# A change to a kernel

A Trainium2 kernel in raw Bass. Each change is traced through the code before it is run; then its result is given, and at the end why.

## The inputs

From the reference program:

~~~python
D_MODEL = 1024
BATCH = 1
SEQ = 512
DEPTH = 2
N_MIXERS = 2
PLE_DIM = 256
ATT_HEADS = 16
ATT_HEAD_DIM = 64
ATT_WIDTH = ATT_HEADS * ATT_HEAD_DIM
QUERY_BLOCK = 128
REC_HEADS = 8
REC_KEY_DIM = 128
REC_VAL_DIM = 128
REC_WIDTH = REC_HEADS * REC_KEY_DIM
REC_VWIDTH = REC_HEADS * REC_VAL_DIM
CHUNK = 64
N_ATT_LAYERS = (DEPTH + 1) // 2
N_REC_LAYERS = DEPTH // 2
EPS = 1e-6
DEPTH_2 = 1
GRID_W = 64
F32 = jnp.float32
HY_WIDTH = D_MODEL // 4
NA_HEAD_DIM = 64
NA_WIDTH = D_MODEL // 2
NA_HEADS = NA_WIDTH // NA_HEAD_DIM
POOL_WIDTH = D_MODEL // 4
POOL_WINDOWS = (2, 4, 8, 16)
POOL_GROUPS = len(POOL_WINDOWS)
POOL_GROUP_DIM = POOL_WIDTH // POOL_GROUPS
IN_WIDTH = 3 * HY_WIDTH + 3 * NA_WIDTH + POOL_WIDTH
SHORT_CONV = 3
FILTER_EMB = 33
FILTER_BANDS = (FILTER_EMB - 1) // 2
FILTER_HIDDEN = 64
DECAY_FAST = 0.3
DECAY_SLOW = 1.5
DECAY_TARGET = 1e-2
NA_KH_MAX = 8
NA_KW = 16
N_EXPERTS = 16
EC_CAPACITY = 2
EXPERT_FF = 2 * D_MODEL
_drawn_inputs = setup_inputs
def setup_inputs(seed=0):
    out = dict(first_inputs(seed))
    for name, value in second_inputs(seed + 1).items():
        if name != "x":
            out[name + "_2"] = value
    return out
def setup_inputs(seed=0):
    import zlib
    import numpy as np
    out = dict(_drawn_inputs(seed))
    spreads = {}
    factors = {'norm1_g_2': 3.758,
     'hy_short_b_2': 5.734,
     'hy_f_b1_2': 7.269,
     'hy_f_b2_2': 6.978,
     'hy_f_freq_2': 8.0,
     'na_rpb_2': 8.0,
     'mix_norm_g_2': 5.281,
     'norm2_g_2': 6.831,
     'final_g_2': 2.952}
    for name, (base, spread) in spreads.items():
        noise = np.random.default_rng([zlib.crc32(name.encode()), seed]).standard_normal(out[name].shape)
        drawn = base * np.exp(spread * noise) if base else spread * noise
        out[name] = __import__('jax').numpy.asarray(drawn.astype(out[name].dtype))
    for name, factor in factors.items():
        out[name] = (out[name] * factor).astype(out[name].dtype)
    return out
~~~

## The kernel

This version passes the check below. Parts that the changes do not touch are left out, as marked.

~~~python
from contextlib import ExitStack
import numpy as np
import concourse.bass as bass
from concourse import mybir
F32 = mybir.dt.float32
I32 = mybir.dt.int32
ALU = mybir.AluOpType
ACT = mybir.ActivationFunctionType
AX = mybir.AxisListType.X
P = 128
T = 512
TT = T // P
D = 1024
KT = D // P
EPS = 1e-6
AH, AD = 16, 64
RH = 8
LEVELS = 7
NH = 8
GW = 64
# ... lines 21 to 27 left out
NEG = -1.0e30
# ... lines 29 to 33 left out
    ident = np.eye(P, dtype=np.float32)
# ... lines 35 to 37 left out
    reset = np.ones((P, T), np.float32)
    reset[:, ::P] = 0.0
    cols = np.arange(GW)
# ... lines 41 to 48 left out
    for level in range(LEVELS):
        half = 1 << level
# ... lines 51 to 73 left out
class Ledger:
# ... lines 75 to 84 left out
    def bank(self, name):
        return self.banks[self.index[name] % len(self.banks)]
    def nth(self, name):
        return self.index[name] + 1
    def drained(self, name):
        return self.drain_sem[self.reader[name]], self.rank[name]
    def reused(self, name):
        return self.index[name] >= len(self.banks)
    def freed(self, name):
# ... lines 94 to 99 stand in the diff
        yield (*name, 1), second
    def pre(n, i):
        yield from rows(("u", n, i), "dve", "dve")
    def tail(layer, follow):
# ... lines 104 to 132 left out
    for m in range(KT + 1):
# ... lines 134 to 144 left out
        if m >= 1:
            yield ("o0", m - 1), "dve"
# ... lines 147 to 168 stand in the diff
        yield ("hy", m), "act"
# ... lines 170 to 212 left out
    for half in range(2):
# ... lines 214 to 227 left out
        for half in range(2):
            yield ("add", NE - 1, i, half), "dve"
def two_blocks(nc, a, out):
    ctx = ExitStack()
    with ctx:
        def sb(name, cols, dt=F32, rows=P):
            return ctx.enter_context(nc.sbuf_tensor(name, [rows, cols], dt))
        def sem(name):
            return ctx.enter_context(nc.semaphore(name))
        arena = sb("arena", 49152)
        def cut(off, *dims, rows=P):
            n = int(np.prod(dims))
            v = arena[0:rows, off:off + n]
            if len(dims) == 2:
                return v.rearrange("p (a b) -> p a b", a=dims[0])
            if len(dims) == 3:
                return v.rearrange("p (a b c) -> p a b c", a=dims[0], b=dims[1])
            return v
        H = cut(0, TT, D)
        UT0, UT = cut(28672, KT, T), cut(12288, KT, T)
# ... lines 248 to 256 left out
        mixT = [cut(36864, KT, T), cut(16384, KT, T)]
        hT2 = cut(28672, KT, T)
        gate_rows = [cut(40960 + 1024 * n, 2, T) for n in range(2)]
        y_rows = cut(43008, 2, T)
# ... lines 261 to 274 stand in the diff
        v2 = cut(36864, TT, T)
        mix = cut(38912, TT, D)
# ... lines 277 to 301 left out
        ident, causal, reset = tab[:, 0:P], tab[:, P:P + T], tab[:, P + T:P + 2 * T]
# ... lines 303 to 305 left out
        cols = sb("cols", 90)
        gain_u = [cols[:, 0:8], cols[:, 8:16], cols[:, 16:24], cols[:, 24:32]]
        gain_mix = cols[:, 32:40]
# ... lines 309 to 314 stand in the diff
        nmx = small[:, 32:40]
        rs = small[:, 40:48]
        rinv = small[:, 48:52]
        lw = [small[:, 52 + 8 * n:60 + 8 * n] for n in range(5)]
        eb1 = small[:, 92:96]
# ... lines 320 to 323 left out
        mean, root = small[:, 240:252], small[:, 252:264]
        minus_half = small[:, 264:265]
        tile_ss, tile_mean, tile_rstd, tile_tmp = [small[:, c:c + 12] for c in (272, 160, 172, 184)]
        wfl = sb("wfl", KT * AH)
        w_small = wfl[:, :].rearrange("p (k n) -> p k n", k=KT)
# ... lines 329 to 335 stand in the diff
        fwork2 = [cut(45056 + T * n, T, rows=64) for n in range(4)]
        zc, fwout = cut(47104, T, rows=33), cut(47616, T, rows=64)
        banks = [ctx.enter_context(nc.psum_tensor(f"bank{n}", [P, T], F32)) for n in range(8)]
        filled, by_act, by_dve = sem("filled"), sem("drained_act"), sem("drained_dve")
        led = Ledger(list(psum_jobs()), banks, by_act, by_dve)
        nth, drained = led.nth, led.drained
# ... lines 342 to 347 left out
        misc = sem("misc_loaded")
        squares = sem("squares_summed")
        scaled = sem("rows_scaled")
        mean_ready, root_out = sem("mean_square_ready"), sem("root_ready")
        slabs = {}
        def slab(name, src, kt, n, at, after):
            slabs[name] = (src, kt, n, at, after, sem("_".join(str(x) for x in ("loaded", *name))))
        def w_cols(w, c0, n):
            return w[:, c0:c0 + n].rearrange("(k p) n -> p k n", p=P)
        def half_slabs(tag, w, places, after, c0=0):
            for s in range(2):
                slab((*tag, s), w_cols(w, c0 + 512 * s, 512), KT, 512, places[s], after[s])
        wa, wr, wi = a["att_w_in"], a["rec_w_in"], a["w_in_2"]
        p_cols = lambda layer: a["ple_w_proj"][layer].rearrange("(k p) n -> p k n", p=P)
        half_slabs(("v0",), wa, (4096, 8192), (None, None), 2 * D)
        for s in range(4):
            if s == 2:
                half_slabs(("out", 0), a["att_w_out"], (4096, 8192), (("v0", 3, 1),) * 2)
            for n, (tag, c0) in enumerate((("q0", 0), ("k0", D), ("g0", 3 * D))):
                slab((tag, s), w_cols(wa, c0 + 256 * s, 256), KT, 256, 12288 + 6144 * (s % 2) + 2048 * n,
# ... lines 368 to 387 stand in the diff
            _, kt, n, at, _, loaded = slabs[name]
            pe.wait_ge(loaded, 16)
            return cut(at, kt, n)
# ... lines 391 to 408 left out
        scores_in, probs_in = sem("scores_shifted"), sem("probs_ready")
# ... lines 410 to 418 stand in the diff
        sin_in, sin_out = sem("sine_in"), sem("sine_out")
# ... lines 420 to 429 left out
        def _(sp):
# ... lines 431 to 453 left out
            for n in range(12 * NE):
# ... lines 455 to 466 left out
                shape, src = expert_slab(n)
# ... lines 468 to 473 left out
        def _(pool):
            roots = [0]
            def tile_root(c):
                roots[0] += 1
                pool.wait_ge(mean_set, roots[0])
                pool.tensor_tensor(tile_rstd[:, c:c + 1], tile_mean[:, c:c + 1], minus_half, ALU.pow).then_inc(root_set, 1)
# ... lines 480 to 483 left out
            pool.memset(minus_half, -0.5).then_inc(half_set, 1)
# ... lines 485 to 487 left out
            pool.dma_start(w_small, w_cols(wa, 4 * D, AH)).then_inc(forget_loaded, 16)
            pool.dma_start(bf[0:AH, :], a["att_b_f"]).then_inc(forget_loaded, 16)
            pool.dma_start(tab[:, P:], a["table"][:, P:]).then_inc(tab_loaded, 16)
            pool.dma_start(maskt[:, :], a["masks"]).then_inc(misc, 16)
# ... lines 492 to 498 stand in the diff
            for dst0, src0, n in ((64, 0, R), (0, 0, 64), (64 + R, 0, 64)):
# ... lines 500 to 506 left out
            for g in range(4):
                r0 = 64 * (g % 2)
                pool.dma_start(poolw[r0:r0 + 64, P * (g // 2) + r0:P * (g // 2) + r0 + 64],
                               a["pool_w_2"][g]).then_inc(poolw_loaded, 16)
            def load_row(src):
                pool.dma_start(row[:, :], src.partition_broadcast(P)).then_inc(dma_row, 16)
# ... lines 513 to 523 left out
            load_p(0)
# ... lines 525 to 555 stand in the diff
            pool.memset(hy[:, :, 0:1], 0.0).then_inc(hy_edges, 1)
            pool.memset(hy[:, :, T + 1:T + 2], 0.0).then_inc(hy_edges, 1)
            for n in range(4):
                pool.dma_start(dft[n], a["dft"][n].rearrange("(k p) n -> p k n", p=P)).then_inc(dft_loaded, 16)
            pool.dma_start(w_small, a["w_router_2"].rearrange("(k p) n -> p k n", p=P)).then_inc(router_loaded, 16)
            pool.wait_ge(filled, nth(("u", 2, 3, 1)))
            pool.dma_start(zc, a["filter_z"]).then_inc(zc_loaded, 16)
            pool.dma_start(fwout, a["hy_f_wout_2"]).then_inc(zc_loaded, 16)
# ... lines 564 to 570 left out
            for h in range(NH):
                if h >= 2:
                    pool.wait_ge(*drained(("s2", h - 2, 0)))
                for par in range(2):
                    src = bass.AP(a["rpb_padded"].tensor,
# ... lines 576 to 583 left out
        def _(pe):
            def job_bank(name):
                if led.reused(name):
                    pe.wait_ge(*led.freed(name))
                return led.bank(name)
            def tile_transposes(tag, i, src):
                for half in range(2):
                    bank = job_bank((*tag, i, half))
                    for k in range(4):
                        c = P * (4 * half + k)
                        mm = pe.transpose(bank[:, P * k:P * k + P], src[:, c:c + P], ident)
                    mm.then_inc(filled, 1)
            def tile_done(tag, i):
                for half in range(2):
                    pe.wait_ge(*drained((*tag, i, half)))
            def channel_major(tag, m, w, c, xT):
                bank = job_bank((tag, m))
# ... lines 601 to 609 stand in the diff
            def projection_cm(tag, slabs_, groups, xT):
                for m in range(groups):
# ... lines 612 to 628 stand in the diff
                    tile_transposes(("h", layer), i, H[:, i, :])
# ... lines 630 to 634 left out
                    tile_rows(("gate", layer), ("gate", layer), hT2, i)
# ... lines 636 to 661 left out
            def head_scores(m, n):
                h = 2 * m + n
                for i in range(TT):
                    bank = job_bank(("s0", h, i))
                    pe.matmul(bank[:, 0:P * (i + 1)], q0[m % 2][:, n, P * i:P * i + P], k0[m % 2][:, n, 0:P * (i + 1)],
                              start=True, stop=True).then_inc(filled, 1)
# ... lines 668 to 685 left out
            for m in range(KT + 1):
# ... lines 687 to 692 left out
                if m < KT:
# ... lines 694 to 699 left out
                    head_scores(m, 0)
                    head_scores(m, 1)
                if m >= 1:
# ... lines 703 to 729 stand in the diff
                        mm = pe.matmul(bank[:, 64 * c:64 * c + 64], kl1[:, level, P * c:P * c + P],
# ... lines 731 to 748 stand in the diff
                                   start=True, stop=(c == 0))
                    if c:
                        pe.wait_ge(*drained(("state", h, c - 1)))
# ... lines 752 to 766 stand in the diff
            pe.matmul(bank[0:64, :], fw[0:33, 0:64], zc, start=True, stop=True).then_inc(filled, 1)
            projection_cm("hy", 2, 6, UT)
            pe.wait_ge(*led.freed(("fh2",)))
# ... lines 770 to 776 left out
            for i in range(TT):
                pe.wait_ge(*led.freed(("fh3", i)))
# ... lines 779 to 965 left out
        def _(act):
            roots = [0]
            def square_root(c=4):
                roots[0] += 1
                act.wait_ge(mean_ready, roots[0])
                act.activation(root[:, 0:c], mean[:, 0:c], ACT.Sqrt).then_inc(root_out, 1)
# ... lines 972 to 992 left out
            def copy(dst, name, src=None, scale=1.0, func=ACT.Identity):
                act.wait_ge(filled, nth(name))
                bank = led.bank(name)
                act.activation(dst, bank[:, :] if src is None else src(bank), func, scale=scale).then_inc(by_act, 1)
# ... lines 997 to 1007 left out
            def transposed(tag, i, dst):
                copy(dst[:, 0:4, P * i:P * i + P], (*tag, i, 0), src=lambda b: b[:, :].rearrange("p (k t) -> p k t", k=4))
# ... lines 1010 to 1055 left out
            for i in range(TT):
                for half in range(2):
                    copy(i1[:, i, 512 * half:512 * half + 512], ("i1", i, half))
            act.wait_ge(lb_dve, 2)
# ... lines 1060 to 1085 stand in the diff
            def chunk_exps(h):
# ... lines 1087 to 1114 stand in the diff
            def sine(n):
# ... lines 1116 to 1178 left out
        def _(dve):
            steps = [0]
            def step(ins):
                steps[0] += 1
                ins.then_inc(dve_step, 1)
                dve.wait_ge(dve_step, steps[0])
            roots = [0]
            def finish_root(c):
                roots[0] += 1
                dve.wait_ge(root_out, roots[0])
                r, m, t = rstd[:, 0:c], mean[:, 0:c], root[:, 0:c]
                step(dve.reciprocal(r, t))
                step(dve.tensor_tensor(t, r, r, ALU.mult))
                step(dve.tensor_tensor(t, t, m, ALU.mult))
                step(dve.tensor_scalar(t, t, -0.5, 1.5, ALU.mult, ALU.add))
                step(dve.tensor_tensor(r, r, t, ALU.mult))
# ... lines 1195 to 1233 left out
            def copy(dst, name, src=None):
                dve.wait_ge(filled, nth(name))
                bank = led.bank(name)
                dve.tensor_copy(dst, bank[:, :] if src is None else src(bank)).then_inc(by_dve, 1)
# ... lines 1238 to 1282 left out
                def rows(i):
                    if i >= 2:
                        dve.wait_ge(filled, nth(("u", layer + 1, i - 2, 1)))
                    pre(layer + 1, i, u_rows[i % 2])
# ... lines 1287 to 1338 left out
            for m in range(KT + 1):
                if m >= 1:
                    for n in range(2):
                        h = 2 * m - 2 + n
                        row_inverses(h, None)
                        for i in range(TT):
                            pr = cut(prob0[n] + tri[i], P * (i + 1))
                            ins = dve.tensor_scalar(pr, pr, rinv[:, i:i + 1], None, ALU.mult)
# ... lines 1347 to 1362 left out
                if m >= 1:
                    dve.wait_ge(*drained(("g0", m - 1)))
                    dve.wait_ge(filled, nth(("o0", m - 1)))
                    dve.tensor_tensor(mixT[0][:, m - 1, :], led.bank(("o0", m - 1))[:, :], g0[(m - 1) % 2], ALU.mult
                                      ).then_inc(by_dve, 1)
            tail(0, UT, gain_u[1])
            dve.tensor_tensor(lw[0], lb1, lb0, ALU.subtract).then_inc(lb_dve, 1)
            dve.wait_ge(lb_dve, 1)
            dve.scalar_tensor_tensor(lw[1], lw[0], -1.0, lw[0], ALU.mult, ALU.min).then_inc(lb_dve, 1)
            dve.wait_ge(lb_act, 2)
            dve.wait_ge(lb_dve, 2)
            step(dve.scalar_tensor_tensor(lw[4], lw[0], 0.0, lw[2], ALU.min, ALU.subtract))
# ... lines 1375 to 1404 stand in the diff
                    dve.wait_ge(filled, nth(("level", h - 2, LEVELS - 1)))
# ... lines 1406 to 1412 stand in the diff
                ins.then_inc(expo_in, 1)
# ... lines 1414 to 1433 stand in the diff
                    n = 64 // half
                    dve.wait_ge(filled, nth(("level", h, level)))
                    bank = led.bank(("level", h, level))
                    src = bank[:, 0:256].rearrange("p (c n s) -> p c n s", c=TT, n=n)
                    dst = sT.rearrange("p c (n g s) -> p c n g s", g=2, s=half)[:, :, :, 1, :]
# ... lines 1439 to 1444 stand in the diff
                    bank = led.bank(("state", h, c))
                    if c == 0:
                        dve.tensor_copy(st1[:, 0, :], bank[:, 0:P]).then_inc(by_dve, 1)
# ... lines 1448 to 1473 stand in the diff
                x, r = fwork2[0], fwork2[1]
                dve.tensor_scalar(x, bank[0:64, :], fpar[0:64, b:b + 1], fpar[0:64, 2:3], ALU.add, ALU.mult).then_inc(by_dve, 1)
# ... lines 1476 to 1578 left out
            def out_rows(i):
                for half in range(2):
                    c = slice(512 * half, 512 * half + 512)
                    dve.wait_ge(filled, nth(("out2", i, half)))
                    dve.tensor_tensor(H[:, i, c], H[:, i, c], led.bank(("out2", i, half))[:, :], ALU.add).then_inc(by_dve, 1)
# ... lines 1584 to 1644 left out
                dve.scalar_tensor_tensor(H[:, i, c], moe.bank(("add", e, i, half))[:, :], aff[:, NE * i + e:NE * i + e + 1],
                                         H[:, i, c], ALU.mult, ALU.add).then_inc(moe_dve, 1)
# ... lines 1647 to 1667 left out
            for i in range(TT):
# ... lines 1669 to 1675 stand in the diff
    import concourse.bacc as bacc
    from concourse.bass_utils import run_bass_kernel_spmd
    v = {n: np.asarray(x) for n, x in inputs.items()}
    column = lambda x: x.reshape(-1, P).T
    arrays = {n: v[n] for n in INPUTS}
# ... lines 1681 to 1688 stand in the diff
    arrays["filter_params"] = np.stack([v["hy_f_b1_2"][0], v["hy_f_b2_2"][0], v["hy_f_freq_2"][0]], axis=1)
    taps = v["hy_short_w_2"][0]
    parts = [v["norm_pre"][0], v["norm_pre"][1], v["norm1_g_2"][0], v["norm2_g_2"][0], v["mix_norm_g_2"][0],
# ... lines 1692 to 1697 stand in the diff
    given, a = {}, {}
# ... lines 1699 to 1701 left out
    a["rpb_padded"] = nc.dram_tensor("rpb_padded", (NH * RPB_ROWS * RPB_COLS + 128,), F32, kind="Internal").ap()
# ... lines 1703 to 1706 left out
~~~

## The check

Each version is built for the chip and then run in the instruction-level simulator with its race detector on. The run must end, and the outputs must be finite and agree with the reference within bounds. A version can fail by a data race, a semaphore race, a deadlock, NaN or inf, wrong values, a read of memory that it has not written, or a refusal by the build. The simulator fills memory that was never written with NaN and refuses most reads of bytes that still belong to an earlier tile.

## Change 1, to the kernel above

~~~diff
--- before.py
+++ after.py
@@ -94,6 +94,13 @@
         return self.drained(self.jobs[self.index[name] - len(self.banks)][0])
 def turn(n):
     return "act" if n % 2 == 0 else "dve"
+FIRST_HEADS = [("f1", 0), ("f1", 1), ("q1", 0), ("q1", 1), ("f1", 2), ("g1", 0), ("g1", 1)]
+def before_state(h):
+    return [("q1", h + 2)] if h + 2 < RH else [("g1", 3 if h == RH - 2 else 5)]
+def after_output(h):
+    if h + 3 < RH:
+        return [("f1", h + 3)]
+    return {RH - 3: [("g1", 2)], RH - 2: [("g1", 4)], RH - 1: [("g1", 6), ("g1", 7)]}[h]
 def psum_jobs():
     def rows(name, first, second):
         yield (*name, 0), first
@@ -147,22 +154,23 @@
         if m < KT:
             yield ("g0", m), "act"
     yield from tail(0, lambda i: rows(("i1", i), "act", "act"))
-    for h in range(RH):
-        yield ("f1", h), "dve"
-    for m in range(8):
-        yield ("q1", m), "act"
-    for i in range(TT):
-        yield from rows(("g1", i), "act", "act")
+    for tag, h in FIRST_HEADS:
+        yield (tag, h), ("dve" if tag == "f1" else "act")
     for h in range(RH):
         yield ("diag", h), "dve"
         for level in range(LEVELS):
             yield ("level", h, level), "dve"
         yield ("kw", h), "act"
+        if h >= 1:
+            yield ("t1", h - 1), "dve"
+        for tag, j in before_state(h):
+            yield (tag, j), "act"
         for c in range(TT - 1):
             yield ("state", h, c), "dve"
         yield ("o1", h), "dve"
-    for i in range(TT):
-        yield from rows(("mixed", 1, i), "act", "dve")
+        for tag, j in after_output(h):
+            yield (tag, j), ("dve" if tag == "f1" else "act")
+    yield ("t1", RH - 1), "dve"
     yield from tail(1, lambda i: [(("v2", i), "act")])
     yield ("fh1",), "dve"
     for m in range(6):
@@ -261,14 +269,15 @@
         u_rows = [cut(44032 + 1024 * n, D) for n in range(2)]
         junk = cut(46080, D)
         pT = [cut(47104, 2, T), cut(38912, 2, T)]
-        q1, k1, b1 = cut(16384, RH, T), cut(20480, RH, T), cut(24576, RH, T)
-        i1, g1 = cut(28672, TT, D), cut(32768, TT, D)
-        expo = [cut(12288, LEVELS, T), cut(36864, LEVELS, T)]
-        kl1 = cut(40448, LEVELS, T)
-        sT1 = [cut(44032, TT, P), cut(44544, TT, P)]
-        qd1, kd1 = cut(45056, T), cut(45568, T)
-        kw1, st1, oraw1, osq1 = cut(46080, 3, P), cut(46464, 3, P), cut(46848, TT, P), cut(47360, TT, P)
-        fwork = [[cut(36864 + 4096 * s + T * n, T) for n in range(7)] for s in range(2)]
+        i1 = cut(28672, TT, D)
+        q1, k1, b1 = [[cut(43008 + 1024 * n + T * s, T) for s in range(2)] for n in range(3)]
+        expo = [cut(20480 + 3584 * n, LEVELS, T) for n in range(2)]
+        kl1 = cut(8192, LEVELS, T)
+        sT1 = [cut(27648, TT, P), cut(28160, TT, P)]
+        qd1, kd1 = cut(11776, T), cut(46080, T)
+        kw1, st1 = cut(46592, 3, P), cut(46976, 3, P)
+        onorm, osq1, gate1 = cut(47360, TT, P), cut(47872, TT, P), cut(48384, T)
+        fwork = [[cut(36864 + 3072 * s + T * n, T) for n in range(6)] for s in range(2)]
         dft = [cut(16384 + 2048 * n, TT, T) for n in range(4)]
         hy = cut(24576, 6, T + 2)
         q2, k2 = cut(28672, NH, T, rows=AD), cut(32768, NH, T, rows=AD)
@@ -309,6 +318,7 @@
         hyw = [cols[:, 40 + 6 * n:46 + 6 * n] for n in range(4)]
         skip = cols[:, 64:66]
         lb0, lb1 = cols[:, 66:74], cols[:, 74:82]
+        rgain = cols[:, 82:83]
         small = sb("small", 284)
         ss, rstd = small[:, 0:12], small[:, 12:24]
         mx = small[:, 24:32]
@@ -329,7 +339,6 @@
         bf = sb("bf", 1)
         fpar = sb("fpar", 3)
         row = sb("row", D)
-        rgain = sb("rgain", P)
         pscale = sb("pscale", 256)
         poolw = sb("poolw", 2 * P)
         fw = sb("fw", 64 + 64)
@@ -368,20 +377,30 @@
                      ("g0", 2 * s - 3) if s >= 2 else None)
         half_slabs(("gate", 0), a["ple_w_gate"][0], (16384, 20480), (("g0", 7),) * 2)
         slab(("ple", 0), p_cols(0), 2, D, 24576, ("o0", 7))
-        slab(("f1", 0), w_cols(wr, D, 512), KT, 512, 32768, ("o0", 7))
+        def rec_slab(tag, pair, at, after):
+            c0 = {"q1": 0, "f1": D, "g1": 3 * D}[tag] + 256 * pair
+            slab((tag, pair), w_cols(wr, c0, 256), KT, 256, at, after)
+        rec_slab("f1", 0, 32768, ("o0", 7))
+        rec_slab("q1", 0, 34816, ("o0", 7))
         half_slabs(("i1",), wr, (4096, 8192), (("out", 0, 3, 1),) * 2, 2 * D)
-        slab(("f1", 1), w_cols(wr, D + 512, 512), KT, 512, 4096, ("i1", 3, 1))
-        slab(("q1", 0), w_cols(wr, 0, 512), KT, 512, 8192, ("i1", 3, 1))
-        slab(("q1", 1), w_cols(wr, 512, 512), KT, 512, 32768, ("f1", 3))
-        half_slabs(("g1",), wr, (4096, 8192), (("f1", 7), ("q1", 3)), 3 * D)
-        half_slabs(("out", 1), a["rec_w_out"], (4096, 8192), (("g1", 3, 1),) * 2)
+        rec_slab("f1", 1, 4096, ("i1", 3, 1))
+        rec_slab("g1", 0, 6144, ("i1", 3, 1))
+        rec_slab("q1", 1, 32768, ("f1", 1))
+        rec_slab("f1", 2, 34816, ("q1", 1))
+        rec_slab("q1", 2, 4096, ("f1", 3))
+        rec_slab("f1", 3, 6144, ("g1", 1))
+        rec_slab("q1", 3, 32768, ("q1", 3))
+        rec_slab("g1", 1, 34816, ("f1", 5))
+        rec_slab("g1", 2, 4096, ("q1", 5))
+        rec_slab("g1", 3, 6144, ("f1", 7))
+        half_slabs(("out", 1), a["rec_w_out"], (32768, 8192), (("g1", 3), ("o1", RH - 1)))
         half_slabs(("gate", 1), a["ple_w_gate"][1], (20480, 24576), (("o1", RH - 1),) * 2)
         slab(("ple", 1), p_cols(1), 2, D, 36864, ("o1", RH - 1))
-        slab(("v2", 0), w_cols(wi, 1792, 512), KT, 512, 32768, ("mixed", 1, 3, 1))
-        slab(("hy", 0), w_cols(wi, 0, 512), KT, 512, 4096, ("out", 1, 3, 1))
+        slab(("v2", 0), w_cols(wi, 1792, 512), KT, 512, 4096, ("g1", 7))
+        slab(("hy", 0), w_cols(wi, 0, 512), KT, 512, 32768, ("out", 1, 3, 1))
         slab(("hy", 1), w_cols(wi, 512, 256), KT, 256, 8192, ("out", 1, 3, 1))
         slab(("pool", 0), w_cols(wi, 2304, 256), KT, 256, 10240, ("out", 1, 3, 1))
-        slab(("q2", 0), w_cols(wi, 768, 512), KT, 512, 4096, ("hy", 3))
+        slab(("q2", 0), w_cols(wi, 768, 512), KT, 512, 4096, ("v2", 3))
         slab(("k2", 0), w_cols(wi, 1280, 512), KT, 512, 8192, ("pool", 1))
         half_slabs(("out2",), a["w_out_2"], (4096, 8192), (("q2", 3), ("k2", 3)))
         def need_slab(pe, name):
@@ -410,9 +429,10 @@
         probs_scaled = sem("probs_scaled")
         logs = sem("forget_steps")
         f_dve, f_act = sem("f1_dve"), sem("f1_act")
-        g_scaled = sem("g1_scaled")
+        head_mean, head_root, head_scaled = sem("head_mean_set"), sem("head_root_set"), sem("head_scaled")
+        gate_ready, head_gated = sem("head_gate_ready"), sem("head_gated")
         expo_in, expo_done, decayed = sem("exponents_ready"), sem("exponentials_ready"), sem("decayed_ready")
-        last_in, last_done, gated = sem("chunk_exponents_ready"), sem("chunk_exponentials_ready"), sem("o1_gated")
+        last_in, last_done = sem("chunk_exponents_ready"), sem("chunk_exponentials_ready")
         kl_zero = sem("left_zeroed")
         o_sq = sem("o1_squares")
         lb_dve, lb_act = sem("lb_dve"), sem("lb_act")
@@ -492,7 +512,6 @@
             pool.dma_start(fpar[0:64, :], a["filter_params"]).then_inc(misc, 16)
             pool.dma_start(fw[0:33, 0:64], a["hy_f_w1_2"]).then_inc(misc, 16)
             pool.dma_start(fw[0:64, 64:128], a["hy_f_w2_2"]).then_inc(misc, 16)
-            pool.dma_start(rgain[:, :], a["rec_out_norm"].partition_broadcast(P)).then_inc(misc, 16)
             pool.dma_start(pscale[:, :], a["pool_scale_2"].partition_broadcast(P)).then_inc(misc, 16)
             R = NH * RPB_ROWS * RPB_COLS
             flat = a["na_rpb_2"]
@@ -525,31 +544,40 @@
             tail_roots()
             pool.wait_ge(h_mixed, 4)
             load_row(a["norm_post"][1])
-            pool.wait_ge(filled, nth(("g1", 3, 1)))
-            pool.wait_ge(f_dve, 4 * RH)
+            pool.wait_ge(filled, nth(("i1", 3, 1)))
             pool.memset(kl1, 0.0).then_inc(kl_zero, 1)
             pool.wait_ge(kl_zero, 1)
-            pool.wait_ge(*drained(("q1", 7)))
-            pool.wait_ge(f_act, 6 * RH)
-            for h in range(RH):
-                e = expo[h % 2]
+            def decayed_levels(h):
+                e, q, k = expo[h % 2], q1[h % 2], k1[h % 2]
+                pool.wait_ge(*drained(("q1", h)))
                 pool.wait_ge(expo_done, h + 1)
                 if h >= 1:
                     pool.wait_ge(filled, nth(("level", h - 1, LEVELS - 1)))
                 for level in range(LEVELS):
                     half = 1 << level
                     ev = e[:, level, :].rearrange("p (n g s) -> p n g s", g=2, s=half)
-                    qv = q1[:, h, :].rearrange("p (n g s) -> p n g s", g=2, s=half)
-                    kv = k1[:, h, :].rearrange("p (n g s) -> p n g s", g=2, s=half)
+                    qv = q.rearrange("p (n g s) -> p n g s", g=2, s=half)
+                    kv = k.rearrange("p (n g s) -> p n g s", g=2, s=half)
                     lv = kl1[:, level, :].rearrange("p (n g s) -> p n g s", g=2, s=half)
                     pool.tensor_tensor(ev[:, :, 1, :], ev[:, :, 1, :], qv[:, :, 1, :], ALU.mult
                                        ).then_inc(decayed, 1)
                     pool.tensor_tensor(lv[:, :, 0, :], ev[:, :, 0, :], kv[:, :, 0, :], ALU.mult
                                        ).then_inc(decayed, 1)
+            def decayed_chunk(h):
                 pool.wait_ge(last_done, 3 * h + 3)
-                pool.tensor_tensor(qd1, qd1, q1[:, h, :], ALU.mult).then_inc(decayed, 1)
-                pool.tensor_tensor(kd1[:, 0:384], kd1[:, 0:384], k1[:, h, 0:384], ALU.mult).then_inc(decayed, 1)
-            pool.wait_ge(filled, nth(("mixed", 1, 3, 1)))
+                pool.tensor_tensor(qd1, qd1, q1[h % 2], ALU.mult).then_inc(decayed, 1)
+                pool.tensor_tensor(kd1[:, 0:384], kd1[:, 0:384], k1[h % 2][:, 0:384], ALU.mult).then_inc(decayed, 1)
+            decayed_levels(0)
+            decayed_chunk(0)
+            for h in range(RH):
+                if h + 1 < RH:
+                    decayed_levels(h + 1)
+                pool.wait_ge(decayed, min(16 * h + 30, 16 * RH))
+                pool.wait_ge(head_mean, h + 1)
+                pool.tensor_tensor(rstd[:, 0:4], mean[:, 0:4], minus_half.broadcast_to([P, 4]), ALU.pow).then_inc(head_root, 1)
+                pool.wait_ge(head_root, h + 1)
+                if h + 1 < RH:
+                    decayed_chunk(h + 1)
             load_p(1)
             tail_roots()
             pool.wait_ge(filled, nth(("ple", 1, 3, 1)))
@@ -601,9 +629,11 @@
                 for k in range(KT):
                     mm = pe.matmul(bank[:, :], w[:, k, c:c + P], xT[:, k, :], start=(k == 0), stop=(k == KT - 1))
                 mm.then_inc(filled, 1)
-            def token_major(name, w, xT, i, c=0, n=512, kt=KT):
+            def token_major(name, w, xT, i, c=0, n=512, kt=KT, last_ready=None):
                 bank = job_bank(name)
                 for k in range(kt):
+                    if k == kt - 1 and last_ready is not None:
+                        pe.wait_ge(*last_ready)
                     mm = pe.matmul(bank[:, 0:n], xT[:, k, P * i:P * i + P], w[:, k, c:c + n],
                                    start=(k == 0), stop=(k == kt - 1))
                 mm.then_inc(filled, 1)
@@ -612,17 +642,17 @@
                     if m % 4 == 0:
                         w = need_slab(pe, (tag, m // 4))
                     channel_major(tag, m, w, P * (m % 4), xT)
-            def tile_rows(tag, slab_name, xT, i):
+            def tile_rows(tag, slab_name, xT, i, last_ready=None):
                 for half in range(2):
                     w = need_slab(pe, (*slab_name, half))
-                    token_major((*tag, i, half), w, xT, i)
+                    token_major((*tag, i, half), w, xT, i, last_ready=last_ready)
             def pre(n, i, src):
                 pe.wait_ge(scaled, 4 * n + i + 1)
                 tile_transposes(("u", n), i, src)
-            def tail(layer, follow):
-                def out_rows(i):
-                    tile_rows(("out", layer), ("out", layer), mixT[layer], i)
-                out_rows(0)
+            def tail(layer, follow, last_ready):
+                def out_rows(i, last_ready=None):
+                    tile_rows(("out", layer), ("out", layer), mixT[layer], i, last_ready)
+                out_rows(0, last_ready)
                 out_rows(1)
                 for i in range(TT):
                     pe.wait_ge(h_mixed, 4 * layer + i + 1)
@@ -703,27 +733,31 @@
                     pair_values(m - 1)
                 if m < KT:
                     pair_projection("g0", m)
-            pe.wait_ge(*drained(("o0", KT - 1)))
-            tail(0, lambda i: tile_rows(("i1",), ("i1",), UT, i))
-            projection_cm("f1", 2, 8, UT)
-            projection_cm("q1", 2, 8, UT)
-            for i in range(TT):
-                tile_rows(("g1",), ("g1",), UT, i)
-            pe.wait_ge(*drained(("q1", 7)))
-            pe.wait_ge(f_act, 6 * RH)
+            pe.wait_ge(*drained(("o0", KT - 2)))
+            tail(0, lambda i: tile_rows(("i1",), ("i1",), UT, i), drained(("o0", KT - 1)))
+            def head_projection(tag, h):
+                channel_major(tag, h, need_slab(pe, (tag, h // 2)), P * (h % 2), UT)
+            def head_turned(h):
+                pe.wait_ge(head_scaled, h + 1)
+                bank = job_bank(("t1", h))
+                for c in range(TT):
+                    mm = pe.transpose(bank[:, P * c:P * c + P], onorm[:, c, :], ident)
+                mm.then_inc(filled, 1)
+            for tag, h in FIRST_HEADS:
+                head_projection(tag, h)
             pe.wait_ge(*drained(("i1", 3, 1)))
             for h in range(RH):
-                pe.wait_ge(*led.freed(("diag", h)))
-                bank = led.bank(("diag", h))
+                q, k = q1[h % 2], k1[h % 2]
+                pe.wait_ge(decayed, 16 * h + 2)
+                bank = job_bank(("diag", h))
                 for c in range(TT):
-                    mm = pe.matmul(bank[:, P * c:P * c + P], k1[:, h, P * c:P * c + P], q1[:, h, P * c:P * c + P],
+                    mm = pe.matmul(bank[:, P * c:P * c + P], k[:, P * c:P * c + P], q[:, P * c:P * c + P],
                                    start=True, stop=True)
                 mm.then_inc(filled, 1)
                 for level in range(LEVELS):
                     half = 1 << level
                     pe.wait_ge(decayed, 16 * h + 2 * level + 2)
-                    pe.wait_ge(*led.freed(("level", h, level)))
-                    bank = led.bank(("level", h, level))
+                    bank = job_bank(("level", h, level))
                     ev = expo[h % 2][:, level, :].rearrange("p (n g s) -> p n g s", g=2, s=half)
                     n = 64 // half
                     for c in range(TT):
@@ -731,18 +765,19 @@
                                        ev[:, n * c:n * c + n, 1, :], start=True, stop=True)
                     mm.then_inc(filled, 1)
                 pe.wait_ge(decayed, 16 * h + 16)
-                pe.wait_ge(*led.freed(("kw", h)))
-                bank = led.bank(("kw", h))
+                bank = job_bank(("kw", h))
                 for c in range(TT - 1):
                     mm = pe.transpose(bank[:, P * c:P * c + P], kd1[:, P * c:P * c + P], ident)
                 mm.then_inc(filled, 1)
+                if h >= 1:
+                    head_turned(h - 1)
+                for tag, j in before_state(h):
+                    head_projection(tag, j)
                 pe.wait_ge(*drained(("kw", h)))
                 for c in range(TT - 1):
-                    pe.wait_ge(*led.freed(("state", h, c)))
-                    bank = led.bank(("state", h, c))
+                    bank = job_bank(("state", h, c))
                     pe.matmul(bank[:, 0:P], kw1[:, c, :], i1[:, c, P * h:P * h + P], start=True, stop=True).then_inc(filled, 1)
-                pe.wait_ge(*led.freed(("o1", h)))
-                bank = led.bank(("o1", h))
+                bank = job_bank(("o1", h))
                 pe.wait_ge(*drained(("level", h, LEVELS - 1)))
                 for c in range(TT):
                     mm = pe.matmul(bank[:, P * c:P * c + P], sT1[h % 2][:, c, :], i1[:, c, P * h:P * h + P],
@@ -752,15 +787,14 @@
                         mm = pe.matmul(bank[:, P * c:P * c + P], qd1[:, P * c:P * c + P], st1[:, c - 1, :],
                                        start=False, stop=True)
                 mm.then_inc(filled, 1)
-            pe.wait_ge(gated, 4 * RH)
-            for i in range(TT):
-                tile_transposes(("mixed", 1), i, g1[:, i, :])
-            for i in range(TT):
-                tile_done(("mixed", 1), i)
+                for tag, j in after_output(h):
+                    head_projection(tag, j)
+            head_turned(RH - 1)
+            pe.wait_ge(head_gated, RH - 3)
             def value_rows(i):
                 token_major(("v2", i), need_slab(pe, ("v2", 0)), UT, i)
-            tail(1, value_rows)
-            pe.wait_ge(misc, 96)
+            tail(1, value_rows, drained(("t1", RH - 1)))
+            pe.wait_ge(misc, 80)
             pe.wait_ge(zc_loaded, 32)
             pe.wait_ge(*led.freed(("fh1",)))
             bank = led.bank(("fh1",))
@@ -1060,26 +1094,21 @@
             act.activation(lw[2], lw[1], ACT.Exp).then_inc(lb_act, 1)
             act.wait_ge(lb_act, 1)
             act.activation(lw[2], lw[2], ACT.Ln, bias=1.0).then_inc(lb_act, 1)
-            def gates_of(h):
+            def forget_softplus(h):
                 w = fwork[h % 2]
                 act.wait_ge(f_dve, 4 * h + 1)
                 act.activation(w[1], w[1], ACT.Exp).then_inc(f_act, 1)
                 act.wait_ge(f_act, 6 * h + 1)
                 act.activation(w[1], w[1], ACT.Ln, bias=1.0).then_inc(f_act, 1)
+            def forget_floor(h):
+                w = fwork[h % 2]
                 act.wait_ge(f_dve, 4 * h + 3)
                 act.activation(w[4], w[2], ACT.Abs, bias=lw[0][:, h:h + 1]).then_inc(f_act, 1)
-                act.activation(k1[:, h, :], w[3], ACT.Exp, bias=lw[3][:, h:h + 1]).then_inc(f_act, 1)
+                act.activation(k1[h % 2], w[3], ACT.Exp, bias=lw[3][:, h:h + 1]).then_inc(f_act, 1)
                 act.wait_ge(f_act, 6 * h + 3)
                 act.activation(w[4], w[4], ACT.Exp, scale=-1.0).then_inc(f_act, 1)
                 act.wait_ge(f_act, 6 * h + 5)
                 act.activation(w[4], w[4], ACT.Ln, bias=1.0).then_inc(f_act, 1)
-            for h in range(RH):
-                gates_of(h)
-            for m in range(8):
-                copy(q1[:, m, :], ("q1", m))
-            for i in range(TT):
-                for half in range(2):
-                    copy(g1[:, i, 512 * half:512 * half + 512], ("g1", i, half), func=ACT.Silu)
             def level_exps(h):
                 act.wait_ge(expo_in, h + 1)
                 act.activation(expo[h % 2], expo[h % 2], ACT.Exp).then_inc(expo_done, 1)
@@ -1087,28 +1116,52 @@
                 if h >= 1:
                     act.wait_ge(filled, nth(("o1", h - 1)))
                     act.wait_ge(*drained(("state", h - 1, 2)))
-                act.activation(qd1, b1[:, h, :], ACT.Exp).then_inc(last_done, 1)
-                act.activation(eb1, b1[:, h, :].rearrange("p (c t) -> p c t", c=TT)[:, :, P - 1], ACT.Exp
+                act.activation(qd1, b1[h % 2], ACT.Exp).then_inc(last_done, 1)
+                act.activation(eb1, b1[h % 2].rearrange("p (c t) -> p c t", c=TT)[:, :, P - 1], ACT.Exp
                                ).then_inc(last_done, 1)
                 act.wait_ge(last_in, h + 1)
                 act.activation(kd1[:, 0:384], kd1[:, 0:384], ACT.Exp).then_inc(last_done, 1)
+            def head_squares(h):
+                act.wait_ge(filled, nth(("o1", h)))
+                if h >= 1:
+                    act.wait_ge(o_sq, h)
+                bank = led.bank(("o1", h))
+                for i in range(TT):
+                    ins = act.activation(osq1[:, i, :], bank[:, P * i:P * i + P], ACT.Square, accum_out=ss[:, i:i + 1])
+                ins.then_inc(o_sq, 1)
+            def late_gate(h):
+                if h >= 3:
+                    act.wait_ge(head_gated, h - 2)
+                copy(gate1, ("g1", h), func=ACT.Silu)
+            forget_softplus(0)
+            forget_floor(0)
+            copy(q1[0], ("q1", 0))
             level_exps(0)
             chunk_exps(0)
+            forget_softplus(1)
+            forget_floor(1)
+            copy(q1[1], ("q1", 1))
+            for h in range(2):
+                copy(mixT[1][:, h, :], ("g1", h), func=ACT.Silu)
             for h in range(RH):
                 if h + 1 < RH:
                     level_exps(h + 1)
                 copy(kw1[:, :, :], ("kw", h), src=lambda b: b[:, 0:384].rearrange("p (c t) -> p c t", c=3))
+                if h + 2 < RH:
+                    forget_softplus(h + 2)
+                for tag, j in before_state(h):
+                    if tag == "q1":
+                        copy(q1[j % 2], ("q1", j))
+                    else:
+                        late_gate(j)
+                if h + 2 < RH:
+                    forget_floor(h + 2)
+                head_squares(h)
                 if h + 1 < RH:
                     chunk_exps(h + 1)
-                act.wait_ge(*drained(("o1", h)))
-                if h >= 1:
-                    act.wait_ge(gated, 4 * h)
-                for i in range(TT):
-                    act.activation(osq1[:, i, :], oraw1[:, i, :], ACT.Square, accum_out=ss[:, i:i + 1]
-                                   ).then_inc(o_sq, 1)
-                square_root()
-            for i in range(TT):
-                transposed(("mixed", 1), i, mixT[1])
+                for tag, j in after_output(h):
+                    if tag == "g1":
+                        late_gate(j)
             tail(1)
             for i in range(TT):
                 copy(v2[:, i, :], ("v2", i))
@@ -1375,30 +1428,27 @@
             step(dve.tensor_scalar(lw[1], lw[0], -1.0, None, ALU.mult))
             step(dve.scalar_tensor_tensor(lw[3], lw[1], 0.0, lw[2], ALU.min, ALU.subtract))
             step(dve.tensor_tensor(lw[0], lw[3], lw[4], ALU.subtract))
-            for h in range(RH):
+            def forget_in(h):
                 w = fwork[h % 2]
-                hc = slice(h, h + 1)
                 if h >= 2:
                     dve.wait_ge(f_act, 6 * (h - 2) + 6)
                 dve.wait_ge(filled, nth(("f1", h)))
-                bank = led.bank(("f1", h))
-                dve.tensor_copy(w[0], bank[:, :]).then_inc(by_dve, 1)
+                dve.tensor_copy(w[0], led.bank(("f1", h))[:, :]).then_inc(by_dve, 1)
                 dve.wait_ge(*drained(("f1", h)))
                 dve.scalar_tensor_tensor(w[1], w[0], -1.0, w[0], ALU.mult, ALU.min).then_inc(f_dve, 1)
+            def forget_log(h):
+                w = fwork[h % 2]
                 dve.wait_ge(f_act, 6 * h + 2)
                 dve.scalar_tensor_tensor(w[2], w[0], 0.0, w[1], ALU.min, ALU.subtract).then_inc(f_dve, 1)
                 dve.wait_ge(f_dve, 4 * h + 2)
                 dve.tensor_tensor(w[3], w[2], w[0], ALU.subtract).then_inc(f_dve, 1)
-                step(dve.tensor_scalar(w[5], w[2], lw[3][:, hc], lw[4][:, hc], ALU.add, ALU.max))
+                step(dve.tensor_scalar(w[5], w[2], lw[3][:, h:h + 1], lw[4][:, h:h + 1], ALU.add, ALU.max))
+            def forget_sum(h):
+                w = fwork[h % 2]
                 dve.wait_ge(f_act, 6 * h + 6)
                 step(dve.tensor_tensor(w[5], w[5], w[4], ALU.add))
-                dve.tensor_tensor_scan(b1[:, h, :], reset, w[5], 0.0, ALU.mult, ALU.add).then_inc(f_dve, 1)
-            dve.wait_ge(*drained(("g1", 3, 1)))
-            for i in range(TT):
-                gv = g1[:, i, :].rearrange("p (h v) -> p h v", h=RH)
-                dve.tensor_tensor(gv, gv, rgain[:, None, :].broadcast_to([P, RH, P]), ALU.mult
-                                  ).then_inc(g_scaled, 1)
-            dve.wait_ge(f_dve, 4 * RH)
+                dve.tensor_tensor_scan(b1[h % 2], reset, w[5], 0.0, ALU.mult, ALU.add).then_inc(f_dve, 1)
+                dve.wait_ge(f_dve, 4 * h + 4)
             def exponents(h):
                 e = expo[h % 2]
                 if h >= 2:
@@ -1406,7 +1456,7 @@
                 for level in range(LEVELS):
                     half = 1 << level
                     ev = e[:, level, :].rearrange("p (n g s) -> p n g s", g=2, s=half)
-                    bv = b1[:, h, :].rearrange("p (n g s) -> p n g s", g=2, s=half)
+                    bv = b1[h % 2].rearrange("p (n g s) -> p n g s", g=2, s=half)
                     mid = bv[:, :, 0, half - 1:half].broadcast_to([P, T // (2 * half), half])
                     dve.tensor_tensor(ev[:, :, 1, :], bv[:, :, 1, :], mid, ALU.subtract)
                     ins = dve.tensor_tensor(ev[:, :, 0, :], mid, bv[:, :, 0, :], ALU.subtract)
@@ -1414,20 +1464,16 @@
             def chunk_exponents(h):
                 if h >= 1:
                     dve.wait_ge(filled, nth(("kw", h - 1)))
-                bc = b1[:, h, 0:384].rearrange("p (c t) -> p c t", c=3)
+                bc = b1[h % 2][:, 0:384].rearrange("p (c t) -> p c t", c=3)
                 dve.tensor_tensor(kd1[:, 0:384].rearrange("p (c t) -> p c t", c=3),
                                   bc[:, :, P - 1:P].broadcast_to([P, 3, P]), bc, ALU.subtract
                                   ).then_inc(last_in, 1)
-            exponents(0)
-            chunk_exponents(0)
-            for h in range(RH):
-                if h + 1 < RH:
-                    exponents(h + 1)
+            def head_scores(h):
                 sT = sT1[h % 2]
                 dve.wait_ge(filled, nth(("diag", h)))
                 bank = led.bank(("diag", h))
                 dve.tensor_tensor(sT, bank[:, :].rearrange("p (c t) -> p c t", c=TT),
-                                            ident[:, None, :].broadcast_to([P, TT, P]), ALU.mult).then_inc(by_dve, 1)
+                                  ident[:, None, :].broadcast_to([P, TT, P]), ALU.mult).then_inc(by_dve, 1)
                 for level in range(LEVELS):
                     dve.wait_ge(*drained(("level", h, level - 1) if level else ("diag", h)))
                     half = 1 << level
@@ -1439,6 +1485,7 @@
                     mk = maskt[:, 64 * level:64 * level + 64].rearrange("p (n s) -> p n s", n=n)
                     mk = mk[:, None].broadcast_to([P, TT, n, half])
                     dve.copy_predicated(dst, mk, src).then_inc(by_dve, 1)
+            def head_states(h):
                 dve.wait_ge(last_done, 3 * h + 2)
                 for c in range(TT - 1):
                     dve.wait_ge(filled, nth(("state", h, c)))
@@ -1448,26 +1495,71 @@
                     else:
                         dve.wait_ge(*drained(("state", h, c - 1)))
                         dve.scalar_tensor_tensor(st1[:, c, :], st1[:, c - 1, :], eb1[:, c:c + 1],
-                                                           bank[:, 0:P], ALU.mult, ALU.add).then_inc(by_dve, 1)
+                                                 bank[:, 0:P], ALU.mult, ALU.add).then_inc(by_dve, 1)
+            def head_mean_square(h):
+                dve.wait_ge(o_sq, h + 1)
+                dve.tensor_scalar(mean[:, 0:4], ss[:, 0:4], 1.0 / P, EPS, ALU.mult, ALU.add).then_inc(head_mean, 1)
+                dve.wait_ge(head_mean, h + 1)
+            def head_normed(h):
+                r, m, t = rstd[:, 0:4], mean[:, 0:4], root[:, 0:4]
+                dve.wait_ge(head_root, h + 1)
+                step(dve.tensor_tensor(t, r, r, ALU.mult))
+                step(dve.tensor_tensor(t, t, m, ALU.mult))
+                step(dve.tensor_scalar(t, t, -0.5, 1.5, ALU.mult, ALU.add))
+                step(dve.tensor_tensor(r, r, t, ALU.mult))
+                dve.wait_ge(filled, nth(("o1", h)))
+                dve.tensor_tensor(onorm, led.bank(("o1", h))[:, :].rearrange("p (c t) -> p c t", c=TT),
+                                  r[:, :, None].broadcast_to([P, TT, P]), ALU.mult).then_inc(by_dve, 1)
+                dve.wait_ge(*drained(("o1", h)))
+                dve.tensor_copy(root[:, 4:5], r[:, 0:1]).then_inc(head_scaled, 1)
+            def head_turned(h, gate):
+                dve.wait_ge(filled, nth(("t1", h)))
+                bank, dst = led.bank(("t1", h))[:, :], mixT[1][:, h, :]
+                if gate is None:
+                    dve.tensor_scalar(dst, bank, rgain, None, ALU.mult).then_inc(by_dve, 1)
+                else:
+                    dve.wait_ge(*drained(("g1", h)))
+                    dve.scalar_tensor_tensor(dst, bank, rgain, gate, ALU.mult, ALU.mult).then_inc(by_dve, 1)
+            def late_gate(h):
+                dst = mixT[1][:, h, :]
+                dve.wait_ge(*drained(("t1", h)))
+                dve.wait_ge(*drained(("g1", h)))
+                dve.tensor_tensor(dst, dst, gate1, ALU.mult).then_inc(head_gated, 1)
+            for h in range(2):
+                forget_in(h)
+                forget_log(h)
+                forget_sum(h)
+                if h == 0:
+                    exponents(0)
+                    chunk_exponents(0)
+            for h in range(RH):
+                if h + 1 < RH:
+                    exponents(h + 1)
+                if h + 2 < RH:
+                    forget_in(h + 2)
+                head_scores(h)
+                if h >= 1:
+                    head_turned(h - 1, mixT[1][:, h - 1, :] if h <= 2 else None)
+                if h + 2 < RH:
+                    forget_log(h + 2)
+                head_states(h)
                 if h + 1 < RH:
                     chunk_exponents(h + 1)
-                if h >= 1:
-                    dve.wait_ge(gated, 4 * h)
-                copy(oraw1[:, :, :], ("o1", h), src=lambda b: b[:, :].rearrange("p (c t) -> p c t", c=TT))
-                dve.wait_ge(o_sq, 4 * h + 4)
-                dve.tensor_scalar(mean[:, 0:4], ss[:, 0:4], 1.0 / P, EPS, ALU.mult, ALU.add
-                                  ).then_inc(mean_ready, 1)
-                finish_root(4)
-                dve.wait_ge(g_scaled, 4)
-                for i in range(TT):
-                    gs = g1[:, i, P * h:P * h + P]
-                    dve.scalar_tensor_tensor(gs, oraw1[:, i, :], rstd[:, i:i + 1], gs, ALU.mult, ALU.mult
-                                             ).then_inc(gated, 1)
-            for i in range(TT):
-                transposed(("mixed", 1), i, 1, mixT[1], None)
+                if h == RH - 2:
+                    late_gate(3)
+                head_mean_square(h)
+                if h + 2 < RH:
+                    forget_sum(h + 2)
+                elif h == RH - 1:
+                    late_gate(5)
+                head_normed(h)
+                for tag, j in after_output(h):
+                    if tag == "g1" and j < RH - 1:
+                        late_gate(j)
+            head_turned(RH - 1, gate1)
             tail(1, UT, gain_u[2])
             def sine_argument(name, b, n):
-                dve.wait_ge(misc, 96)
+                dve.wait_ge(misc, 80)
                 dve.wait_ge(filled, nth(("u", 2, 3, 1)))
                 dve.wait_ge(filled, nth(name))
                 bank = led.bank(name)
@@ -1669,7 +1761,7 @@
                 r = h_root(4, i)
                 dve.scalar_tensor_tensor(rows_out[:, i, :], H[:, i, :], r, row[:, :],
                                          ALU.mult, ALU.mult).then_inc(final_in, 1)
-INPUTS = ["x", "p", "norm_post", "att_w_in", "att_b_f", "att_w_out", "rec_w_in", "rec_out_norm", "rec_w_out",
+INPUTS = ["x", "p", "norm_post", "att_w_in", "att_b_f", "att_w_out", "rec_w_in", "rec_w_out",
           "ple_w_proj", "ple_w_gate", "w_in_2", "hy_f_w1_2", "hy_f_w2_2", "hy_f_wout_2", "na_rpb_2", "pool_w_2",
           "pool_scale_2", "w_out_2", "w_router_2", "w_gate_2", "w_up_2", "w_down_2", "final_g_2"]
 def kernel(**inputs):
@@ -1681,8 +1773,7 @@
     arrays["x"] = v["x"][0]
     arrays["p"] = v["p"][:, 0].transpose(0, 2, 1)
     for n in ("att_w_in", "att_w_out", "rec_w_in", "rec_w_out", "w_in_2", "hy_f_w1_2", "hy_f_w2_2",
-              "hy_f_wout_2", "pool_w_2", "w_out_2", "w_router_2", "w_gate_2", "w_up_2", "w_down_2", "rec_out_norm",
-              "pool_scale_2"):
+              "hy_f_wout_2", "pool_w_2", "w_out_2", "w_router_2", "w_gate_2", "w_up_2", "w_down_2", "pool_scale_2"):
         arrays[n] = v[n][0]
     arrays["att_b_f"] = v["att_b_f"].reshape(AH, 1)
     arrays["na_rpb_2"] = v["na_rpb_2"][..., ::-1].reshape(-1)
@@ -1692,6 +1783,7 @@
              taps[0], taps[1], taps[2], v["hy_short_b_2"][0], v["hy_skip_2"][0], v["rec_lb"][0], v["rec_lb"][1]]
     packed = np.zeros((P, 90), np.float32)
     packed[:, 0:82] = np.concatenate([column(x) for x in parts], axis=1)
+    packed[:, 82] = v["rec_out_norm"][0]
     arrays["cols"] = packed
     arrays.update(constants())
     nc = bacc.Bacc("TRN2", target_bir_lowering=False, num_devices=1)
~~~

### Trace

**Step 1. Inventory.**
- - Job list: g1 becomes per-head jobs, and f1 and q1 are spread over the heads. `t1` replaces `mixed`, and the order within a head changes.
- Arena: q1, k1 and b1 become two-slot buffers. expo, kl1, sT1, qd1, kd1, kw1 and st1 move. onorm and gate1 are new, and fwork shrinks to 6×512.
- `rgain` becomes `cols[:, 82:83]`, and `misc` loses one DMA (96 to 80).
- Slabs: twelve rec slabs of 2048 words; out1, v2, hy and q2 change place or condition.
- Semaphores: head_mean, head_root, head_scaled, gate_ready and head_gated come in; g_scaled and gated go.
- Pool: levels and chunk are split, and it computes `pow` per head.
- PE: `last_ready`, head projections, `head_turned`.
- ACT and DVE: the forget work is spread over the heads, and late gates are added.
- Host: rec_out_norm is packed into column 82.

**Step 2. Arena.** fwork takes 36864..43008, q1 43008..44032, k1 ..45056, b1 ..46080, kd1 ..46592, kw1 ..46976, st1 ..47360, onorm ..47872, osq1 ..48384, gate1 ..48896, under 49152. expo takes 20480..27648 and sT1 ..28672. kl1 is 8192..11776 and qd1 ..12288. None of these overlap.

Older tenants: kl1 lies in the second i1 slab, and the memset waits `filled, nth(("i1", 3, 1))`. expo lies on the gate0 and ple0 slabs. It is first written after `forget_sum(0)`, hence after f1 0, which PE issues after those reads; matmuls complete in program order according to the Trainium skill's TensorE page. k1 and b1 lie on u_rows, whose transposes also precede f1 0.

**Step 3. Slab reuse.** q1,1 at 32768 follows ("f1",1), the last user of f1,0. f1,2 at 34816 follows q1 1. q1,2 at 4096 follows f1 3, f1,3 at 6144 follows g1 1, and q1,3 follows q1 3. g1,1 follows f1 5, g1,2 follows q1 5, g1,3 follows f1 7.

Does out1,0 (32768..36864) after g1 3 cut off q1,3? q1 6 and 7 are issued at h=4 and 5; g1 3 at h=6. No. out1,1 overlaps kl1 and qd1, and waits for o1 7. v2 at 4096..8192 waits for g1 7, the last user there.

Could list order block a load? The first late need is f1 4 at the end of h=1. f1,2 stands before q1,2 in the list and needs only q1 1. g1 4 (h=6) needs g1,2, whose condition was met at h=3. No cycle.

**Step 4. Ledger ranks.** PE's order per head is diag, seven levels, kw, t1(h-1), before_state, three states, o1, after_output, as in `psum_jobs`.
- ACT drains q1 0, q1 1, g1 0, g1 1, then kw, before_state and any after_output gate: equal.
- DVE drains f1 0, f1 1, then f1 2 (in trip 0, before diag 0), scores, t1(h-1), states, o1, and f1 h+3 at the start of the next trip: equal.

**Step 5. Banks.** From h=1 a head has 16 jobs, so level 5 waits for o1(h-1), level 6 for f1(h+2), o1 for level 5, and f1 h+3 for level 6. DVE runs `forget_in(h + 2)` before `head_scores(h)`, so level 6 is freed. In head 0, level 4 reuses f1 2's bank, drained before `head_scores(0)`. Levels 5 and 6 reuse g1 0 and g1 1, which ACT drains before its loop. At the end t1 7 reuses t1 6's bank, drained in trip 7.

**Step 6. Cross-engine cycle, trip h.** PE at level 5 of head h needs `head_normed(h-1)`, which needs head_root h. Before that pow, Pool does `decayed_levels(h)`. This needs q1 h drained, expo_done h+1 and level (h-1,6) filled, and none depends on PE reaching level 5 of h. ACT's softplus for h+2 needs f1 h+2, issued after o1(h-1); its floor needs `forget_log(h + 2)`, which comes after t1(h-1). DVE's log needs ACT's softplus, issued before that floor. The chain advances.

**Step 7. Counts.** decayed: 14 and 2 for head 0. The pow wait is 16h+30: 30 at h=0, 78 at h=3, min(142,128)=128 at h=7, which are Pool's own totals. PE's 16h+2 implies k1 too: expo_done h+1 follows a scan that waited `f_act, 6 * h + 6`. f_dve gives 1+2+1 per head, never interleaved between heads, so 4h+1, 4h+3 and 4h+4 hold. head_gated rises for heads 2, 3, 4, 5, 6 in DVE order. ACT's gates 3..7 wait 1..5, so gate1 is never refilled early. PE's final wait, RH-3=5, matches.

**Step 8. Two-slot reuse.** ACT writes q1 and k1 for h+2 after kw(h), which waited decayed 16h+16: diag h and both Pool readers are done. b1 is rewritten in `forget_sum(h + 2)` after o_sq h+1. ACT's `head_squares(h)` needs o1(h), which needs last_done 3h+3 through decayed, so ACT's b1 reads are over. onorm is rewritten after `filled` of t1(h-1).

ss: ACT rewrites it after o1(h+1) is filled, and level 5's bank wait puts that after DVE's mean. mean and rstd pass DVE to Pool to DVE through head_mean and head_root. Could ACT and DVE meet in o1's bank? ACT reads it for squares, and DVE reads only after head_root, past o_sq.

**Step 9. Values and operands.** The transpose of (token, value) gives (value, token), so `rgain` per partition is right, and g1 is channel-major in the same layout. Heads 0 and 1 keep the gate in mixT; heads 2..6 multiply later; head 7 uses gate1. The root is pow(-0.5) and one Newton step. Each DVE product reads at most one PSUM tensor. Pool's pow reads SBUF only.

**Step 10. misc.** Printed increments are masks, fpar, fw twice and pscale: 80. Both printed waits became 80. What orders the `maskt` read before that is in lines left out; no count is guessed. The old `square_root` and `finish_root` calls leave in pairs with their mean_ready increments.

**Step 11. Tails.** `last_ready` defers only k=7. Layer 0 first waits o0 6 drained, then o0 7 before its final matmul. In layer 1 heads 2..6 have head_gated 5; heads 0 and 1 were drained by DVE before those increments; head 7 is t1 7. load_p(1) on fwork[0] follows head_mean 8, after head 6's work. hy at 32768 waits for out 1's last row; k2's data arrives there only after PE has read hy.

**Step 12. Weighing.** No printed line fails. The riskiest new access is the shared gate1 and mixT multiply, closed by `act.wait_ge(head_gated, h - 2)`. The remaining doubt is an unseen wait on misc. The forecast is a pass.

Verdict before the run: it passes the check (chance of passing: 83 in 100).

### Result

The version passed the check. It also gave the right result on a Trainium2 chip.

## Why change 1 passed

A near version failed with a data race:

~~~text
RaceCondition: Single-core race (core 0)
WRITE(arena) without proper synchronization with prior op WRITE(arena) which is Pool instruction #190, but this WRITE is only synchronized with Pool instructions through #189. The current op is SDMA packets on HWDGE queue of SP (qSPDynamicHW) engines 0,1,2,3,4,5,6,7,8,9,10,11,12,13,14,15 (#38 on engine 0).
Prior Instruction I-807 :  PL TensorTensor wait:S[chunk_exponentials_ready]>=24 out=[dt.float32@arena_set+11776:[[49152, 128], [1, 512]]] in=[dt.float32@arena_set+11776:[[49152, 128], [1, 512]], dt.float32@arena_set+43520:[[49152, 128], [1, 512]]] op=AluOpType.mult  update:S[decayed_ready]++1
[cut]
~~~

From that version to this one:

~~~diff
--- before.py
+++ after.py
@@ -394,5 +394,5 @@
         rec_slab("g1", 2, 4096, ("q1", 5))
         rec_slab("g1", 3, 6144, ("f1", 7))
-        half_slabs(("out", 1), a["rec_w_out"], (32768, 8192), (("g1", 3), ("level", RH - 1, LEVELS - 1)))
+        half_slabs(("out", 1), a["rec_w_out"], (32768, 8192), (("g1", 3), ("o1", RH - 1)))
         half_slabs(("gate", 1), a["ple_w_gate"][1], (20480, 24576), (("o1", RH - 1),) * 2)
         slab(("ple", 1), p_cols(1), 2, D, 36864, ("o1", RH - 1))
~~~

The place most easily broken is the load of the second `("out", 1)` slab. It is 4096 words at 8192, so it covers `kl1` (8192..11776) and `qd1` (11776..12288). Its condition here is `("o1", RH - 1)`.

PE issues o1 7 after `pe.wait_ge(decayed, 16 * h + 16)`, which is 128 at h=7. It also reads `qd1` in that job. So a filled o1 7 means that both of Pool's chunk products are done and that PE's own reads are over.

The near version waited for `("level", RH - 1, LEVELS - 1)`. That job waits only for decayed 112 + 12 + 2 = 126. The products on `qd1` and `kd1` are increments 127 and 128.

The message names the pair: SP's DMA write, and I-807, a Pool multiply at 11776 waiting `chunk_exponentials_ready` >= 24 = 3·7+3, which is `qd1` of head 7. "Through #189" is likely head 6's `pow`: level 6 of head 7 comes after the wait on o1 6's bank, which DVE drains after `head_root`.

The rule, that a load into reused bytes which engine instructions last wrote and read must wait for an event after that last writer and reader, follows from the code and the message. A chip run of the near version: not run.

The trace in hindsight. The forecast was right. Step 3 decided it with "out1,1 overlaps kl1 and qd1, and waits for o1 7". It did not count decayed 126 against 128, and step 12 put the main risk at `gate1` instead.

Step 5 is false in "From h=1 a head has 16 jobs": head 7 has 17, since it ends with g1 6 and g1 7. It is also false in "level 6 for f1(h+2)": in heads 6 and 7 that bank held g1 2 and g1 4, drained by ACT. Both waits still close. Step 3 is false in "The first late need is f1 4 at the end of h=1": q1 2, which PE issues in head 0, already needs the reloaded slab q1,1. That load waits only for f1 1 and stands before f1,2 in the list, so it does not block.

Steps 10 and 11 rested partly on left-out lines (the `maskt` wait, `load_p`). The pass settles those doubts for the simulator.

To carry over. When a slab load reuses a work buffer, tie it to a job issued after the last write of every buffer under it, which makes or follows their last read, and compare the semaphore count that job waits for with the writer's final count: here 126 against 128.
